# A change to a kernel

A Trainium2 kernel in Tile. Each change is traced through the code before it is run; then its result is given, and at the end why.

## The inputs

From the reference program:

~~~python
D_MODEL = 1024
BATCH = 1
SEQ = 512
DEPTH = 1
CHUNK = 64
N_META = 16
Q_BLOCK = 128
EPS = 1e-6
GLA_HEADS = 4
GLA_DK = 64
GLA_DV = 128
GLA_GATE_RANK = 16
GLA_TAU = 16.0
GLA_QK = GLA_HEADS * GLA_DK
GLA_VW = GLA_HEADS * GLA_DV
MLA_HEADS = 4
MLA_Q_RANK = 256
MLA_KV_RANK = 128
MLA_NOPE = 128
MLA_ROPE = 64
MLA_V = 128
MLA_OUT = MLA_HEADS * MLA_V
ROPE_BASE = 10000.0
D_MIX = GLA_VW + MLA_OUT
IN_WIDTHS = (GLA_QK, GLA_QK, GLA_VW, GLA_VW, GLA_GATE_RANK, MLA_Q_RANK, MLA_KV_RANK, MLA_ROPE)
D_IN = sum(IN_WIDTHS)
N_GROUPS = 8
EXPERTS_PER_GROUP = 8
N_EXPERTS = N_GROUPS * EXPERTS_PER_GROUP
TOP_K = 2
D_EXPERT = 512
MOE_BLOCK = 128
HG_HEADS = 8
HG_DK = 64
HG_DV = 64
HG_WIDTH = HG_HEADS * HG_DK
CONV_WIDTH = 512
CONV_K = 3
N_BRANCH = 2
PEER_HEADS = 8
PEER_NKEYS = 128
PEER_N = PEER_NKEYS * PEER_NKEYS
PEER_QDIM = 256
PEER_HALF = PEER_QDIM // 2
PEER_TOPK = 16
PEER_BLOCK = 128
IN_SPLITS = [HG_WIDTH] * 4 + [CONV_WIDTH] * 3 + [N_BRANCH * D_MODEL]
def setup_inputs(seed=0):
    out = dict(first_inputs(seed))
    for name, value in second_inputs(seed + 1).items():
        if name != "x":
            out[name + "_2"] = value
    return out
def setup_inputs(seed=0):
    import zlib
    import numpy as np
    out = dict(_drawn_inputs(seed))
    spreads = {}
    factors = {'mla_q_norm': 4.65,
     'mla_kv_norm': 3.791,
     'router_group_b': 11.61,
     'router_expert_b': 12.656,
     'hg_lb_logits_2': 4.142,
     'hg_out_norm_g_2': 12.171,
     'norm_final_g_2': 23.859,
     'gla_b_a': 3.236,
     'gla_out_norm': 6.238,
     'ffn_norm': 3.574,
     'norm_ffn_g_2': 10.805}
    for name, (base, spread) in spreads.items():
        noise = np.random.default_rng([zlib.crc32(name.encode()), seed]).standard_normal(out[name].shape)
        drawn = base * np.exp(spread * noise) if base else spread * noise
        out[name] = __import__('jax').numpy.asarray(drawn.astype(out[name].dtype))
    for name, factor in factors.items():
        out[name] = (out[name] * factor).astype(out[name].dtype)
    return out
~~~

## The kernel

This version passes the check below. Parts that the changes do not touch are left out, as marked.

~~~python
import math
from contextlib import ExitStack
from itertools import chain
import numpy as np
import concourse.bass as bass
import concourse.tile as tile
from concourse import mybir
from concourse._compat import with_exitstack
FT = mybir.dt.float32
FR = mybir.dt.float32r
BF = mybir.dt.bfloat16
F16 = mybir.dt.float16
I32 = mybir.dt.int32
U32 = mybir.dt.uint32
I8 = mybir.dt.int8
AF = mybir.ActivationFunctionType
OP = mybir.AluOpType
AX = mybir.AxisListType
PS = bass.MemoryType.PSUM
D = 1024
T = 512
NM = 16
L = T + NM
HL = L // 2
EPS = 1e-6
RING = 4
NEG = -1.0e30
_VECS = [("mix_norm", 8), ("gla_b_a", 2), ("gla_out_norm", 4), ("mla_q_norm", 2), ("mla_kv_norm", 1),
# ... lines 29 to 31 left out
VOFF = {}
# ... lines 33 to 36 left out
NV = _o
CONSTS = ["ident", "ones", "chunk_causal", "before", "blk4", "ones64"]
class K:
    pass
def _dbg(k, name, ap):
    if k.dbg is not None and name in k.dbg:
        k.nc.sync.dma_start(k.dbg[name], ap)
def split(k, pool, src, shape, tag, bufs, tags=None):
    nc = k.nc
    th, tl = tags or (tag + "h", tag + "l")
    hi = pool.tile(shape, FR, name=tag + "h", tag=th, bufs=bufs)
    lo = pool.tile(shape, FR, name=tag + "l", tag=tl, bufs=bufs)
    nc.scalar.activation(hi, src, AF.Copy)
    nc.vector.tensor_tensor(lo, src, hi.bitcast(FT), op=OP.subtract)
    return hi, lo
def mm3(k, outs, wh, wl, xh, xl, first=True, last=True):
    nc = k.nc
    kc = wh.shape[1]
    for c in range(kc):
        for n, (w, x) in enumerate(((wh, xh), (wh, xl), (wl, xh))):
            for o, s in outs:
                nc.tensor.matmul(o, w[:, c, :], x[:, c, s], start=first and c == 0 and n == 0,
                                 stop=last and c == kc - 1 and n == 2)
def phase_a(k):
# ... lines 61 to 64 left out
    with ExitStack() as ctx:
        sb = ctx.enter_context(tc.tile_pool(name="a_sb", bufs=1, reuse_waits="tile"))
        wk = ctx.enter_context(tc.tile_pool(name="a_wk", bufs=2, reuse_waits="tile"))
        pools = ctx.enter_context(ExitStack())
        ps = pools.enter_context(tc.tile_pool(name="a_ps", bufs=2, reuse_waits="tile", space=PS))
        def pm(n=1, parts=128):
            if n == 1:
                t = ps.tile([128, 512], FT, name="mm", tag="mm", bufs=4)
            else:
                t = ps.tile([128, 2, 512], FT, name="uu", tag="uu", bufs=2)
            return t
        gain = lambda n, c: k.vecs[:, VOFF[n] + c:VOFF[n] + c + 1]
        xg = [sb.tile([128, 8, L], FR, name=f"xg{i}", tag="big", bufs=2) for i in range(2)]
        xh, xl = xg
        rstd = sb.tile([128, L], FT, name="rstd")
        pss = pm(2)
        rope = sb.tile([128, 2, L], FT, name="rope")
        wa2 = sb.tile([80, 256], FT, name="wa2")
        nc.scalar.dma_start(wa2[64:80], I["w_a2"])
        rmask = sb.tile([128, L], FT, name="rmask")
# ... lines 85 to 87 left out
        mrow = sb.tile([1, 128], BF, name="mrow")
        nc.gpsimd.memset(mrow[:, 0:64], 1.0)
        nc.gpsimd.memset(mrow[:, 64:128], 0.0)
        nrow = sb.tile([1, 64], BF, name="nrow")
        nc.gpsimd.memset(nrow, NEG)
        for c in range(8):
# ... lines 94 to 97 left out
            sq = wk.tile([128, L], FT, name="sq", tag="t528", bufs=5)
# ... lines 99 to 102 left out
        sq = wk.tile([128, L], FT, name="sums", tag="t528", bufs=5)
# ... lines 104 to 109 left out
        rcol = sb.tile([128, 5], FT, name="rcol")
# ... lines 111 to 115 left out
        def wunit(w, c0, M, kc=8):
            return split(k, wk, w[:, :, c0:c0 + M], [128, kc, M], f"w{kc}", 2)
        def evac(dst, p, s=None):
            if s is None:
                nc.vector.tensor_tensor(dst.rearrange("p (a b) -> p a b", a=2), p[:dst.shape[0], :, :HL],
                                        r2[:dst.shape[0]], op=OP.mult)
            else:
                nc.vector.tensor_tensor(dst, p, rstd[:, s], op=OP.mult)
        def unit528(w, c0, M, dst):
            wh, wl = wunit(w, c0, M)
            p = pm(2)
            mm3(k, [(p[:M, i, :HL], s) for i, s in enumerate(halves)], wh, wl, xh, xl)
            evac(dst, p)
        def unit512(w, c0, dst):
            wh, wl = wunit(w, c0, 128)
            p = pm()
            mm3(k, [(p, X0)], wh, wl, xh, xl)
            evac(dst, p, X0)
        w = k.load(I["w_in0"], [128, 8, 208])
        nc.sync.dma_start(rope, I["rope"])
        X = sb.tile([80, L], FT, name="X")
        unit528(w, 128, 80, X)
        kv = sb.tile([128, L], FT, name="kv", tag="s2")
        unit528(w, 0, 128, kv)
        w = k.load(I["w_ink"], [128, 8, 256])
        kq = sb.tile([128, 4, L], FT, name="kq", tag="s10")
# ... lines 142 to 146 left out
        b = sb.tile([128, 2, L], FT, name="b", tag="s4")
        for c in range(2):
# ... lines 149 to 152 left out
            xa = wk.tile([128, L], FT, name="xa", tag="t528", bufs=5)
            e = wk.tile([128, L], FT, name="e", tag="t528", bufs=5)
            la = wk.tile([128, L], FT, name="la", tag="t528", bufs=5)
# ... lines 156 to 163 left out
        qz = sb.tile([128, 2, T], FT, name="qz")
# ... lines 165 to 170 left out
        dec = sb.tile([128, 2, 8], FT, name="dec")
        ke = sb.tile([128, 2, T], FT, name="ke")
        k2 = sb.tile([128, 2, L], FT, name="k2")
        for c in range(2):
            last = bx(c)[:, :, 63:64]
            nc.scalar.activation(dec[:, c], bx(c)[:, :, 63], AF.Exp, scale=1.0 / 16)
            eb = wk.tile([128, T], FT, name="eb", tag="t528", bufs=5)
            en = wk.tile([128, T], FT, name="en", tag="t528", bufs=5)
            el = wk.tile([128, L], FT, name="el", tag="t528", bufs=5)
# ... lines 180 to 187 left out
            nc.vector.tensor_tensor(ke[:, c], kz[:, c, X0], en, op=OP.mult)
            nc.vector.tensor_tensor(k2[:, c], kz[:, c], el, op=OP.mult)
        wv = [k.load(I["w_inv"][i], [128, 4, 512]) for i in range(2)]
        vz = sb.tile([128, 5, 512], FT, name="vz", tag="vz")
        pv = [pm() for _ in range(4)] + [pm(2)[:, 0]]
        for c in range(8):
            if c % 2 == 0:
                wh, wl = split(k, wk, wv[c // 4][:, c % 4:c % 4 + 2, :], [128, 2, 512], "w8", 2)
            for j in range(5):
                t0 = NM + 128 * j if j < 4 else 0
                for n, (x, w) in enumerate(((xh, wh), (xh, wl), (xl, wh))):
                    nc.tensor.matmul(pv[j], x[:, c, t0:t0 + 128], w[:, c % 2, :], start=c == 0 and n == 0,
                                     stop=c == 7 and n == 2)
        for j in range(5):
            pr = 128 if j < 4 else NM
            nc.scalar.activation(vz[:pr, j], pv[j][:pr], AF.Copy, scale=rcol[:pr, j:j + 1])
        def latent(z, n, cols, norm):
            kc = len(z)
            p = pm(2)
            sl = halves if cols == L else (slice(0, T),)
            for c in range(kc):
                sq = wk.tile([128, L], FT, name="sq2", tag="t528", bufs=5)
                nc.scalar.activation(sq[:, :cols], z[c], AF.Square)
                for i, s in enumerate(sl):
                    nc.tensor.matmul(p[:, i, :s.stop - s.start], k.ones, sq[:, s], start=c == 0, stop=c == kc - 1)
            rs = wk.tile([128, L], FT, name="rs", tag="t528", bufs=5)
            if cols == L:
                nc.scalar.activation(rs.rearrange("p (a b) -> p a b", a=2), p[:, :, :HL], AF.Sqrt,
                                     scale=1.0 / n, bias=k.eps)
            else:
                nc.scalar.activation(rs[:, :cols], p[:, 0], AF.Sqrt, scale=1.0 / n, bias=k.eps)
            nc.vector.reciprocal(rs[:, :cols], rs[:, :cols])
            hl = sb.tile([128, 2, kc, cols], FR, name=norm, tag="s5" if kc == 1 else "s8")
            hi, lo = hl[:, 0], hl[:, 1]
            for c in range(kc):
                y = wk.tile([128, L], FT, name="y", tag="t528", bufs=5)[:, :cols]
                nc.vector.scalar_tensor_tensor(y, z[c], gain(norm, c), rs[:, :cols], op0=OP.mult, op1=OP.mult)
                nc.scalar.activation(hi[:, c], y, AF.Copy)
                nc.vector.tensor_tensor(lo[:, c], y, hi[:, c].bitcast(FT), op=OP.subtract)
            return hi, lo
        kvh, kvl = latent([kv], 128, L, "mla_kv_norm")
        qlh, qll = latent([ql[:, 0], ql[:, 1]], 256, T, "mla_q_norm")
        _dbg(k, "qlh", qlh.bitcast(FT))
        _dbg(k, "qll", qll.bitcast(FT))
        k2t = sb.tile([128, 5, 256], FT, name="k2t")
        for j in range(5):
            t0, n = (NM + 128 * j, 128) if j < 4 else (0, NM)
            p = pm()
            for c in range(2):
                nc.tensor.transpose(p[:n, 128 * c:128 * c + 128], k2[:, c, t0:t0 + n], k.ident)
            nc.vector.tensor_copy(k2t[:n, j], p[:n, 0:256])
        S = sb.tile([128, 2, 8, 128], FT, name="S")
        p0 = pm()
        for c in range(2):
            pz = [pm(), pm()]
            at = lambda i: p0[:, 128 * c:128 * c + 128] if i == 0 else pz[(i - 1) % 2][:, (i - 1) // 2 * 128:][:, :128]
            for i in (0, 1, 3, 5, 7, 2, 4, 6):
                r0, r1, j = (0, NM, 4) if i == 0 else (64 * ((i - 1) % 2), 64 * ((i - 1) % 2) + 64, (i - 1) // 2)
                for a in range(2):
                    h = 2 * c + a
                    nc.tensor.matmul(at(i)[64 * a:64 * a + 64], k2t[r0:r1, j, 64 * h:64 * h + 64],
                                     vz[r0:r1, j, 128 * h:128 * h + 128], start=True, stop=True)
            nc.vector.tensor_copy(S[:, c, 0], at(0))
            for i in range(1, 8):
                nc.vector.scalar_tensor_tensor(S[:, c, i], S[:, c, i - 1], dec[:, c, i - 1:i], at(i),
                                               op0=OP.mult, op1=OP.add)
        sr = sb.tile([128, 4, T], FT, name="sr")
        for i in range(2):
            w = k.load(I["w_inr"][i], [128, 8, 256])
            for c in range(2):
                unit512(w, 128 * c, sr[:, 2 * i + c])
                nc.scalar.activation(sr[:, 2 * i + c], sr[:, 2 * i + c], AF.Silu)
        wkv = k.load(I["w_kvb"], [128, 1, 1024])
        wqb = k.load(I["w_qb"], [128, 2, 1024])
        qkn = sb.tile([128, 8, L], FT, name="qkn", tag="big", bufs=2)
        kn, qn = qkn[:, 0:4], qkn[:, 4:8, :T]
        vm = sb.tile([128, 5, 512], FT, name="vm", tag="s10")
        wh, wl = split(k, wk, wkv[:, :, 512:], [128, 1, 512], "w8", 2)
        for j in range(5):
            t0 = NM + 128 * j if j < 4 else 0
            p = pm()
            for n, (x, y) in enumerate(((kvh, wh), (kvh, wl), (kvl, wh))):
                nc.tensor.matmul(p, x[:, 0, t0:t0 + 128], y[:, 0], start=n == 0, stop=n == 2)
            pr = 128 if j < 4 else NM
            nc.scalar.activation(vm[:pr, j], p[:pr], AF.Copy)
        qr = sb.tile([128, 2, T], FT, name="qr", tag="s4")
        def query(u):
            wh, wl = split(k, wk, wqb[:, :, 128 * u:128 * u + 128], [128, 2, 128], "w8", 2)
            p = pm()
            mm3(k, [(p, slice(0, T))], wh, wl, qlh, qll)
            return p
        def mla_in(h):
            wh, wl = split(k, wk, wkv[:, :, 128 * h:128 * h + 128], [128, 1, 128], "w8", 2)
            p = pm(2)
            mm3(k, [(p[:, i, :HL], s) for i, s in enumerate(halves)], wh, wl, kvh, kvl)
            nc.scalar.activation(kn[:, h].rearrange("p (a b) -> p a b", a=2), p[:, :, :HL], AF.Copy)
            nc.vector.tensor_copy(qn[:, h], query(h))
            if h % 2 == 0:
                c = h // 2
                nc.vector.tensor_tensor(qr[:, c], query(4 + c), rope[:, 0, X0], op=OP.mult)
                t = wk.tile([128, T], FT, name="t", tag="t528", bufs=5)
                nc.vector.tensor_tensor(t, query(6 + c), rope[:, 1, X0], op=OP.mult)
                nc.vector.tensor_tensor(qr[:, c], qr[:, c], t, op=OP.add)
        mla_in(0)
        kr = sb.tile([128, L], FT, name="kr", tag="s2")
        t = wk.tile([128, L], FT, name="ts", tag="t528", bufs=5)
        nc.vector.tensor_copy(t[0:32], X[32:64])
        nc.vector.tensor_copy(t[32:64], X[0:32])
        nc.vector.tensor_tensor(kr[0:64], X[0:64], rope[0:64, 0], op=OP.mult)
        nc.vector.tensor_tensor(t[0:64], t[0:64], rope[0:64, 1], op=OP.mult)
        nc.vector.tensor_tensor(kr[0:64], kr[0:64], t[0:64], op=OP.add)
        nc.vector.tensor_copy(kr[64:128], kr[0:64])
        gy = sb.tile([128, 2, 4, T], FR, name="gy", tag="big", bufs=2)
        def gla(h):
            c, a = h // 2, h % 2
            rows = slice(64 * a, 64 * a + 64)
            p = pm()
            for j in range(4):
                s = slice(128 * j, 128 * j + 128)
                nc.tensor.matmul(p[:, s], ke[rows, c, s], qz[rows, c, s], start=True, stop=True)
            att = wk.tile([128, 4, 128], FT, name="att", tag="t528", bufs=5)
            nc.vector.tensor_tensor(att, p.rearrange("p (a b) -> p a b", a=4),
                                    k.cmask[:, None, :].to_broadcast([128, 4, 128]), op=OP.mult)
            po = pm()
            for j in range(4):
                nc.tensor.matmul(po[:, 128 * j:128 * j + 128], vz[:, j, 128 * h:128 * h + 128], att[:, j],
                                 start=True, stop=False, skip_group_check=True)
                for i in range(2):
                    s = slice(128 * j + 64 * i, 128 * j + 64 * i + 64)
                    nc.tensor.matmul(po[:, s], S[rows, c, 2 * j + i], qz[rows, c, s], start=False, stop=True,
                                     skip_group_check=True)
            sq = wk.tile([128, T], FT, name="sqo", tag="t528", bufs=5)
            nc.scalar.activation(sq, po, AF.Square)
            p2 = pm()
            nc.tensor.matmul(p2, k.ones, sq, start=True, stop=True)
            rs = wk.tile([128, T], FT, name="rso", tag="t528", bufs=5)
            nc.scalar.activation(rs, p2, AF.Sqrt, scale=1.0 / 128, bias=k.eps)
            nc.vector.reciprocal(rs, rs)
            y = wk.tile([128, T], FT, name="yo", tag="t528", bufs=5)
            nc.vector.tensor_tensor(y, po, rs, op=OP.mult)
            nc.vector.scalar_tensor_tensor(y, y, gain("gla_out_norm", h), sr[:, h], op0=OP.mult, op1=OP.mult)
            nc.scalar.activation(gy[:, 0, h], y, AF.Copy)
            nc.vector.tensor_tensor(gy[:, 1, h], y, gy[:, 0, h].bitcast(FT), op=OP.subtract)
        scale = 192.0 ** -0.5
        def mla_scores(h, j):
            a, c = h % 2, h // 2
            rows = slice(64 * a, 64 * a + 64)
            N = NM + 128 * (j + 1)
            q = slice(128 * j, 128 * j + 128)
            p = pm(2)
            parts = [(0, 0, N)] if N <= 512 else [(0, 0, HL), (1, HL, L)]
            for n, (i, a0, a1) in enumerate(parts):
                nc.tensor.matmul(p[:, i, :a1 - a0], qn[:, h, q], kn[:, h, a0:a1], start=True, stop=False,
                                 skip_group_check=True)
                nc.tensor.matmul(p[:, i, :a1 - a0], qr[rows, c, q], kr[rows, a0:a1], start=False,
                                 stop=False, skip_group_check=True)
            i, a0, a1 = parts[-1]
            nc.tensor.matmul(p[:, i, a1 - a0 - 64:a1 - a0], mrow, nrow, start=False, stop=True,
                             skip_group_check=True)
            np_ = len(parts)
            w_ = parts[0][2]
            src = p[:, :np_, :w_]
            mx = wk.tile([128, 4], FT, name="mx", bufs=4)
            nc.vector.tensor_reduce(mx[:, 0:1], src, axis=AX.XY, op=OP.max, negate=True)
            nc.vector.tensor_scalar(mx[:, 1:2], mx[:, 0:1], scale, None, op0=OP.mult)
            P = wk.tile([128, L], FT, name="P", tag="P", bufs=3)
            Pv = P[:, :N]
            nc.scalar.activation(Pv.rearrange("p (a b) -> p a b", a=np_), src, AF.Exp, scale=scale,
                                 bias=mx[:, 1:2], accum_out=mx[:, 2:3])
            nc.vector.reciprocal(mx[:, 3:4], mx[:, 2:3])
            nc.vector.tensor_scalar(Pv, Pv, mx[:, 3:4], None, op0=OP.mult)
            return P
        def mla_out(h, j, P, po):
            pt = pm()
            pt2 = pm()
            nc.tensor.transpose(pt2[:NM, 0:128], P[:, 0:NM], k.ident)
            for kt in range(j + 1):
                nc.tensor.transpose(pt[:, 128 * kt:128 * kt + 128], P[:, NM + 128 * kt:NM + 128 * kt + 128], k.ident)
            PT = wk.tile([128, 5, 128], FT, name="PT", tag="PT", bufs=2)
            nc.scalar.activation(PT[:, 0:j + 1], pt[:, 0:128 * (j + 1)].rearrange("p (a b) -> p a b", b=128), AF.Copy)
            nc.vector.tensor_copy(PT[:NM, 4], pt2[:NM, 0:128])
            o = po[:, 128 * j:128 * j + 128]
            e = slice(128 * h, 128 * h + 128)
            for kt in range(j + 1):
                nc.tensor.matmul(o, vm[:, kt, e], PT[:, kt], start=kt == 0, stop=False, skip_group_check=True)
            nc.tensor.matmul(o, vm[:NM, 4, e], PT[:NM, 4], start=False, stop=True, skip_group_check=True)
        wo = [k.load(I["w_out"][i], [128, 2, 1024]) for i in range(2)]
        def gla_out(u):
            o = slice(128 * u, 128 * u + 128)
            wh, wl = (wk.tile([128, 4, 128], FR, name=f"wo{n}", tag=f"w8{n}", bufs=2) for n in "hl")
            for i in range(2):
                c = slice(2 * i, 2 * i + 2)
                nc.scalar.activation(wh[:, c], wo[i][:, :, o], AF.Copy)
                nc.vector.tensor_tensor(wl[:, c], wo[i][:, :, o], wh[:, c].bitcast(FT), op=OP.subtract)
            p = pm()
            mm3(k, [(p, slice(0, T))], wh, wl, gy[:, 0], gy[:, 1])
            nc.vector.tensor_tensor(hT[:, u, X0], hT[:, u, X0], p, op=OP.add)
        Y = sb.tile([128, 4, T], FT, name="Y", tag="vz")
        steps = [(h, j) for h in range(4) for j in range(4)]
        ahead, Ps = 1, {}
        GA, GO = [0, 1, 2, 3], [5, 6, 8, 9, 11, 12, 14, 15]
        for i in range(len(steps) + ahead):
            if i < len(steps):
                Ps[i] = mla_scores(*steps[i])
                if i in GA:
                    gla(GA.index(i))
            if i >= ahead:
                h, j = steps[i - ahead]
                if j == 0:
                    po = ps.tile([128, 512], FT, name="mm", tag="mm", bufs=4)
                mla_out(h, j, Ps.pop(i - ahead), po)
                if j == 3:
                    nc.scalar.activation(Y[:, h], po, AF.Copy)
                if h < 3 and j == 0:
                    mla_in(h + 1)
                if i in GO:
                    gla_out(GO.index(i))
        pools.close()
        ps8 = ctx.enter_context(tc.tile_pool(name="a_ps8", bufs=1, reuse_waits="tile", space=PS))
        po = [ps8.tile([128, 512], FT, name=f"po{u}") for u in range(8)]
        for c in range(4):
            if c % 2 == 0:
                w = k.load(I["w_out"][2 + c // 2], [128, 2, 1024])
            wh, wl = split(k, wk, w[:, c % 2], [128, 1024], "w8", 2)
            yh, yl = split(k, wk, Y[:, c], [128, T], "ys", 5, ("t528", "t528"))
            for u in range(8):
                o = slice(128 * u, 128 * u + 128)
                for n, (a, y) in enumerate(((wh, yh), (wh, yl), (wl, yh))):
                    nc.tensor.matmul(po[u], a[:, o], y, start=c == 0 and n == 0, stop=c == 3 and n == 2)
        for u in range(8):
            nc.vector.tensor_tensor(hT[:, u, X0], hT[:, u, X0], po[u], op=OP.add)
        _dbg(k, "h1T", hT[:, :, X0])
def group_sums(k, p, c, sq, w=None):
    g = 32 * (c % 4)
    w = k.ones[:, 0:32] if w is None else w.to_broadcast([128, 32])
    k.nc.tensor.matmul(p[g:g + 32], w, sq, start=c < 4, stop=c >= 4, skip_group_check=True)
def group_cols(k, s, out):
    for j in range(T // 128):
        k.nc.tensor.matmul(out[:, j:j + 1], s[:, 128 * j:128 * j + 128], k.pick, start=True, stop=True)
def col_rsqrt(k, pool, v, tag, out=None):
    nc = k.nc
    tt, ts = nc.vector.tensor_tensor, nc.vector.tensor_scalar
    y, t = (pool.tile(list(v.shape), FT, name=f"{tag}{i}", bufs=1) for i in "yt")
    a = nc.scalar.activation(y, v, AF.Sqrt)
    nc.vector.reciprocal(y, y)
    tt(t, y, y, op=OP.mult)
    tt(t, t, v, op=OP.mult)
    ts(t, t, -0.5, 1.5, op0=OP.mult, op1=OP.add)
    out = y if out is None else out
    b = tt(out, y, t, op=OP.mult)
    k.behind = a.ins, b.ins
    return out
def col_rows(k, p, y):
    for j in range(T // 128):
        k.nc.tensor.matmul(p[:, 128 * j:128 * j + 128], y[:, j:j + 1].to_broadcast([128, 128]), k.ident,
                           start=True, stop=True)
def token_rstd(k, wk, ps, x, n, out, tag="sq"):
    nc = k.nc
    p = ps()
    for c in range(len(x)):
        sq = wk.tile([128, T], FT, name="sq", tag=tag, bufs=3)
        nc.scalar.activation(sq, x[c], AF.Square)
        nc.tensor.matmul(p, k.ones, sq, start=c == 0, stop=c == len(x) - 1)
    nc.scalar.activation(out, p, AF.Sqrt, scale=1.0 / n, bias=k.eps)
    nc.vector.reciprocal(out, out)
def phase_b(k):
    tc, nc, I = k.tc, k.nc, k.I
    G, E = 16, 64
    gain = lambda n, c: k.vecs[:, VOFF[n] + c:VOFF[n] + c + 1]
    hx = k.hT[:, :, NM:]
    with ExitStack() as ctx:
        sb = ctx.enter_context(tc.tile_pool(name="b_sb", bufs=1, reuse_waits="tile"))
        wk = ctx.enter_context(tc.tile_pool(name="b_wk", bufs=2, reuse_waits="tile"))
        ps = ctx.enter_context(tc.tile_pool(name="b_ps", bufs=1, reuse_waits="tile", space=PS))
        k.ring2 = (ctx.enter_context(tc.tile_pool(name="b_ring", bufs=10, reuse_waits="tile")), 10)
        def pm(tag="m", bufs=2):
            return ps.tile([128, 512], FT, name="p" + tag, tag=tag, bufs=bufs)
        iof = sb.tile([128, 64], FT, name="iof")
        nc.gpsimd.iota(iof, pattern=[[1, 64]], base=0, channel_multiplier=0, allow_small_or_imprecise_dtypes=True)
        tid = sb.tile([128, 1], FT, name="tid")
        nc.gpsimd.iota(tid, pattern=[[1, 1]], base=1, channel_multiplier=1, allow_small_or_imprecise_dtypes=True)
        io1 = sb.tile([128, T], FT, name="io1")
        nc.gpsimd.iota(io1, pattern=[[1, T]], base=1, channel_multiplier=0, allow_small_or_imprecise_dtypes=True)
        onb = sb.tile([128, 128], BF, name="onb")
        nc.vector.tensor_copy(onb, k.ones)
        trb = sb.tile([128, 128], BF, name="trb")
        nc.vector.tensor_copy(trb, k.before)
        wr = sb.tile([128, 8, 72], FT, name="wr", tag="wr")
        nc.scalar.dma_start(wr, I["w_router"])
        rb = sb.tile([128, 72], FT, name="rb")
        nc.scalar.dma_start(rb, I["router_bias"])
        tt, ts, stt = nc.vector.tensor_tensor, nc.vector.tensor_scalar, nc.vector.scalar_tensor_tensor
        act = nc.scalar.activation
        gb = k.vecs[:, VOFF["ffn_norm"]:VOFF["ffn_norm"] + 8, None].to_broadcast([128, 8, 72])
        tt(wr, wr, gb, op=OP.mult)
        sums = pm("g", 1)
        lgp = [pm(tag) for tag in "xxoo"]
        for n, tag in enumerate(("xs", "xs", "yh", "yl")):
            sq = wk.tile([128, 2, T], FT, name="sq", tag=tag, bufs=1 + (tag == "xs"))
            for c in (2 * n, 2 * n + 1):
                act(sq[:, c % 2], hx[:, c], AF.Square)
                group_sums(k, sums, c, sq[:, c % 2])
        flat = lambda name, dt=FT: wk.tile([128, T], dt, name=name, tag="u", bufs=8)
        sq = flat("sums")
        nc.vector.tensor_copy(sq, sums)
        pt = pm("g", 1)
        group_cols(k, sq, pt)
        v = sb.tile([128, 4], FT, name="v")
        ts(v, pt[:, 0:4], 1.0 / D, EPS, op0=OP.mult, op1=OP.add)
        rstd = col_rsqrt(k, sb, v, "rs")
        u3 = [sb.tile([128, 4, D], BF, name=f"u{n}") for n in range(3)]
        def rows(c4):
            for j in range(4):
                p = pm("m") if c4 or j < 2 else pm("r", 1)
                for c in range(4):
                    nc.tensor.transpose(p[:, 128 * c:128 * c + 128], hx[:, 4 * c4 + c, 128 * j:128 * j + 128], k.ident)
                a, b, c = (u[:, j, 512 * c4:512 * c4 + 512] for u in u3)
                r = flat("r")
                act(a, p, AF.Copy)
                tt(r, p, a, op=OP.subtract)
                act(b, r, AF.Copy)
                nc.gpsimd.tensor_tensor(c, r, b, op=OP.subtract)
        rows(0)
        for c in range(8):
            for j in range(4):
                nc.tensor.matmul(lgp[j][:, 0:72], hx[:, c, 128 * j:128 * j + 128], wr[:, c], start=c == 0, stop=c == 7)
        lt = sb.tile([128, 4, 72], FT, name="lt", tag="wr")
        for j in range(4):
            stt(lt[:, j], lgp[j][:, 0:72], rstd[:, j:j + 1], rb, op0=OP.mult, op1=OP.add)
        gl, el = lt[:, :, 0:8], lt[:, :, 8:72]
        sm = sb.tile([128, 24, 4], FT, name="sm")
        col = lambda i: sm[:, i]
        bc = lambda ap, n: ap[:, :, None].to_broadcast([128, 4, n])
        t8 = sb.tile([128, 4, 8], FT, name="t8")
        io8 = iof[:, None, 0:8].to_broadcast([128, 4, 8])
        io64 = iof[:, None, 0:64].to_broadcast([128, 4, 64])
        nc.vector.tensor_reduce(col(0), gl, axis=AX.X, op=OP.max)
        tt(t8, gl, bc(col(0), 8), op=OP.is_equal)
        stt(t8, t8, -64.0, io8, op0=OP.mult, op1=OP.add)
        nc.vector.tensor_reduce(col(1), t8, axis=AX.X, op=OP.min)
        ts(col(1), col(1), 64.0, None, op0=OP.add)
        t9 = sb.tile([128, 4, 8], FT, name="t9")
        tt(t9, io8, bc(col(1), 8), op=OP.not_equal)
        ml = sb.tile([128, 4, 64], FT, name="ml")
        m8 = sb.tile([128, 4, 8], FT, name="m8")
        i8 = sb.tile([128, 4, 8], U32, name="i8")
        for j in range(4):
            stt(ml[:, j].rearrange("p (a b) -> p a b", b=8), t9[:, j, :, None].to_broadcast([128, 8, 8]), NEG,
                el[:, j].rearrange("p (a b) -> p a b", b=8), op0=OP.mult, op1=OP.add)
            nc.vector.max(m8[:, j], ml[:, j])
            nc.vector.max_index(i8[:, j], m8[:, j], ml[:, j])
        e12 = sb.tile([128, 4, 2], FT, name="e12")
        nc.vector.tensor_copy(e12, i8[:, :, 0:2])
        o1 = sb.tile([128, 4, 64], FT, name="o1")
        o2 = sb.tile([128, 4, 64], FT, name="o2")
        tt(o1, io64, bc(e12[:, :, 0], 64), op=OP.is_equal)
        tt(o2, io64, bc(e12[:, :, 1], 64), op=OP.is_equal)
        mask = sb.tile([128, 4, 64], BF, name="mask")
        tt(mask, o1, o2, op=OP.add)
        pp = pm()
        for j in range(4):
            for jj in range(j + 1):
                nc.tensor.matmul(pp[:, 64 * j:64 * j + 64], trb if jj == j else onb, mask[:, jj],
                                 start=jj == 0, stop=jj == j)
        for j in range(4):
            nc.tensor.matmul(pp[:, 256:320], onb, mask[:, j], start=j == 0, stop=j == 3)
        place = sb.tile([128, 4, 64], FT, name="place")
        stt(place, pp[:, 0:256].rearrange("p (a b) -> p a b", a=4), 1.0, mask, op0=OP.add, op1=OP.mult)
        ts(place, place, -1.0, None, op0=OP.add)
        io32 = iof[:, None, 0:32].to_broadcast([128, 4, 32])
        aux = sb.tile([128, 4, G, 17], BF, name="aux")
        nri = sb.tile([1, 1], I32, name="nri")
        behind = []
        def gather(g, place=place, late=False):
            sg = wk.tile([128, 4, 4, 32], BF, name="sg", bufs=2)
            for j in range(4):
                behind.append(tt(sg[:, j], place[:, j, 4 * g:4 * g + 4, None].to_broadcast([128, 4, 32]), io32,
                                 op=OP.is_equal).ins)
            xs = wk.tile([128, 8, 128], FT, name="xs", bufs=2)
            def part(c4):
                p = pm("x", 2)
                for c in range(4):
                    o = slice(512 * c4 + 128 * c, 512 * c4 + 128 * c + 128)
                    for j in range(4):
                        for n, u in enumerate(u3):
                            nc.tensor.matmul(p[:, 128 * c:128 * c + 128], u[:, j, o], sg[:, j],
                                             start=j == 0 and n == 0, stop=j == 3 and n == 2)
                for c in range(4):
                    act(xs[:, 4 * c4 + c], p[:, 128 * c:128 * c + 128], AF.Copy, scale=gain("ffn_norm", 4 * c4 + c))
            def finish():
                part(1)
                pa = pm("m", 2)
                for j in range(4):
                    nc.tensor.matmul(pa[:, 0:17], sg[:, j], aux[:, j, g], start=j == 0, stop=j == 3)
                ga = wk.tile([128, 4], FT, name="ga", bufs=2)
                t = wk.tile([128, 17], FT, name="gt", bufs=2)
                nc.vector.tensor_copy(t, pa[:, 0:17])
                t3 = t[:, 0:12].rearrange("p (a b) -> p a b", a=3)
                stt(t3, t3, 1.0, k.blk4[:, None, :].to_broadcast([128, 3, 4]), op0=OP.mult, op1=OP.mult,
                    accum_out=ga[:, 0:1])
                tt(ga[:, 2:4], t[:, 12:15:2], t[:, 13:16:2], op=OP.add)
# ... lines 589 to 594 left out
        def experts(g, nxt, after=None, which=None, early=()):
# ... lines 596 to 626 left out
            yh = wk.tile([128, D], FR, name="yh", bufs=1)
            yl = wk.tile([128, D], FR, name="yl", bufs=1)
# ... lines 629 to 639 left out
        with tc.issue_after(behind[-1]):
# ... lines 641 to 654 left out
            rp = sb.tile([128, 3, 4], BF, name="rp")
            rest = sb.tile([128, 4], FT, name="rrest")
# ... lines 657 to 670 left out
            nr = sb.tile([128, 16], FT, name="nr")
# ... lines 672 to 682 left out
        rest = sb.tile([128, 4, 64], FT, name="rest", tag="ml")
# ... lines 684 to 691 left out
LEVELS = (1, 2, 4, 8, 16, 32)
def phase_c(k):
# ... lines 694 to 698 left out
    with ExitStack() as ctx:
        sb = ctx.enter_context(tc.tile_pool(name="c_sb", bufs=1, reuse_waits="tile"))
        wk = ctx.enter_context(tc.tile_pool(name="c_wk", bufs=2, reuse_waits="tile"))
        ps = ctx.enter_context(tc.tile_pool(name="c_ps", bufs=1, reuse_waits="tile", space=PS))
        k.ring2 = (ctx.enter_context(tc.tile_pool(name="c_ring", bufs=2, reuse_waits="tile")), 2)
        hg = ctx.enter_context(ExitStack())
        hp = hg.enter_context(tc.tile_pool(name="c_hg", bufs=2, reuse_waits="tile"))
        def pm(tag="m", bufs=4):
            return ps.tile([128, 512], FT, name="p" + tag, tag=tag, bufs=4)
        def tmp(name, shape=(128, T), dt=FT):
            return wk.tile(list(shape), dt, name=name, tag="t", bufs=5)
        xh, xl = [sb.tile([128, 8, T], FR, name=f"xg{i}", tag="big", bufs=2) for i in range(2)]
        gg = sb.tile([128, 2, 8], FT, name="gg")
# ... lines 712 to 727 left out
        rc = sb.tile([128, 3, 4], FT, name="rc")
# ... lines 729 to 734 left out
        r12 = sb.tile([128, 2, T], FT, name="r12")
# ... lines 736 to 744 left out
        lm = sb.tile([128, 1 + len(LEVELS), 64], I8, name="lm")
# ... lines 746 to 748 left out
        rmask = sb.tile([128, T], FT, name="rmask")
        nc.gpsimd.memset(rmask, 1.0)
        nc.gpsimd.memset(rmask.rearrange("p (a b) -> p a b", b=64)[:, :, 0:1], 0.0)
        lb = sb.tile([128, 6, 4], FT, name="lb")
# ... lines 753 to 762 left out
        def unit(name, i):
            if i % 2 == 0 or (name, i // 2) not in pieces:
                pieces[name, i // 2] = k.load(I["w2_" + name][i // 2], [128, 8, 256])
            w = pieces[name, i // 2]
            if i % 2:
                del pieces[name, i // 2]
            o = 128 * (i % 2)
            wh, wl = split(k, wk, w[:, :, o:o + 128], [128, 8, 128], "w8", 2)
            p = pm()
            mm3(k, [(p, slice(0, T))], wh, wl, xh, xl)
            return p
        v = hp.tile([128, 4, 512], FT, name="v", bufs=1)
# ... lines 775 to 786 left out
        ya = sb.tile([128, 4, T], FT, name="ya")
        yb = sb.tile([128, 4, T], FT, name="yb")
        def hg_in(i):
# ... lines 790 to 795 left out
            z["k"] = hp.tile([128, T], FT, name="k")
            ts(z["k"], f, -1.0, 1.0, op0=OP.mult, op1=OP.add)
            act(f, f, AF.Ln)
            z["b"] = hp.tile([128, T], FT, name="b")
            nc.vector.tensor_tensor_scan(z["b"], rmask, f, 0.0, op0=OP.mult, op1=OP.add)
            p = unit("hq", i)
            z["q"] = hp.tile([128, T], FT, name="q")
# ... lines 803 to 805 left out
            z["g"] = hp.tile([128, T], FT, name="g")
# ... lines 807 to 824 left out
        acc = hp.tile([128, 8, 128], FT, name="acc", bufs=1)
        kxs = [hp.tile([128, T], FT, name=f"kx{i}", bufs=1) for i in range(2)]
        qxs = [hp.tile([128, 2, T // 2], FT, name=f"qx{i}", bufs=1) for i in range(2)]
        for t in (acc, *kxs, *qxs):
            nc.gpsimd.memset(t, 0.0)
        def hg_core(i, z):
            q, kk, b = z["q"], z["k"], z["b"]
            last = c64(b)[:, :, 63:64]
            dec = hp.tile([128, 8], FT, name="dec")
            act(dec, c64(b)[:, :, 63], AF.Exp)
            k2 = hp.tile([128, T], FT, name="k2", bufs=1)
# ... lines 836 to 838 left out
            qe = hp.tile([128, T], FT, name="qe", bufs=1)
# ... lines 840 to 844 left out
            k2t = hp.tile([128, 4, 128], FT, name="k2t", bufs=1)
            act(k2t, p.rearrange("p (a b) -> p a b", a=4), AF.Copy)
            S = hp.tile([128, 8, 128], FT, name="S", bufs=1)
# ... lines 848 to 881 left out
            for n, m in enumerate(LEVELS):
# ... lines 883 to 885 left out
                d = hp.tile([128, T], FT, name="d")
# ... lines 887 to 923 left out
        mp = ctx.enter_context(tc.tile_pool(name="c_mp", bufs=1, reuse_waits="tile"))
        ah, al, bh, bl = (mp.tile([128, 4, T], FR, name=n) for n in ("ah", "al", "bh", "bl"))
        m = mp.tile([128, 8, T], FT, name="m")
# ... lines 927 to 930 left out
        def branch(name, u, h, l):
            if u % 4 == 0:
                pieces[name] = k.load(I["w2_" + name][u // 4], [128, 4, 512])
            o = 128 * (u % 4)
            wh, wl = split(k, wk, pieces[name][:, :, o:o + 128], [128, 4, 128], "w8", 2)
            p = pm("h", 4)
            mm3(k, [(p, slice(0, T))], wh, wl, h, l)
            return p
# ... lines 939 to 947 left out
        mh, ml = [sb.tile([128, 8, T], FR, name=f"m{i}", tag="big", bufs=2) for i in range(2)]
# ... lines 949 to 972 left out
def phase_d(k):
# ... lines 974 to 978 left out
    NJ, JG, TB, ND, NB = 128, 4, 32, 384, 3
    NG = ND // TB
    JS, G0, U0, RT, PE_ = 72, 16, 30, 2, 122
    with ExitStack() as ctx:
        dr = ctx.enter_context(tc.tile_pool(name="d_dram", bufs=1, space=bass.MemoryType.DRAM))
        sb = ctx.enter_context(tc.tile_pool(name="d_sb", bufs=1, reuse_waits="tile"))
        wk = ctx.enter_context(tc.tile_pool(name="d_wk", bufs=2, reuse_waits="tile"))
        pg = ctx.enter_context(tc.tile_pool(name="d_pg", bufs=2, reuse_waits="tile", space=PS))
        early = ctx.enter_context(ExitStack())
        ep = early.enter_context(tc.tile_pool(name="d_ep", bufs=1, reuse_waits="tile"))
        ps = early.enter_context(tc.tile_pool(name="d_ps", bufs=1, reuse_waits="tile", space=PS))
        def pm(tag="a", bufs=3):
            return (pg if tag == "g" else ps).tile([128, 512], FT, name="p" + tag, tag=tag, bufs=bufs)
        def tmp(name, n=T):
            return wk.tile([128, T], FT, name=name, tag="t", bufs=5)[:, :n]
        ek = ep.tile([128, 3584], FT, name="ek", tag="gs", bufs=2)
# ... lines 995 to 998 left out
        el = ep.tile([128, 4096], FT, name="el", tag="gs", bufs=2)
# ... lines 1000 to 1005 left out
        ioe = ep.tile([128, 128, 8], F16, name="ioe")
# ... lines 1007 to 1010 left out
        xh, xl = [sb.tile([128, 8, T], FR, name=f"xg{i}") for i in range(2)]
        ht = sb.tile([128, D], FT, name="ht")
# ... lines 1013 to 1023 left out
        gdr = dr.tile([NG, 128, NJ, TB], FT, name="gdr")
        stage = {}
        pieces = {}
        def u_chunk(j, dst):
            if j % 2 == 0:
                pieces["u"] = k.load(I["peer_u"][j // 2], [128, 2, 1024])
            w = pieces["u"][:, j % 2].rearrange("p (a b) -> p a b", a=8)
            with tc.high_priority(100):
                wh, wl = split(k, wk, w, [128, 8, 128], "w8", 3)
            pace[0] = wh[:, 0, 0:1].bitcast(FT)
            p = pm() if j < JS else pm("g", 2)
            mm3(k, [(p[:, :ND], slice(0, ND))], wh, wl, xh, xl)
            act(dst, p[:, :ND], AF.Gelu)
        def top16(vals, src, idx, n):
            nc.vector.max(vals[:, 0:8], src)
            nc.vector.max_index(idx[:, 0:8], vals[:, 0:8], src)
            r = ep.tile([128, 128], FT, name="rep", tag="rep", bufs=2)[:, :n]
            nc.vector.match_replace(r, vals[:, 0:8], src, -3.0e38)
            nc.vector.max(vals[:, 8:16], r)
            nc.vector.max_index(idx[:, 8:16], vals[:, 8:16], r)
        ia = sb.tile([128, 128], I32, name="ia")
        gg = sb.tile([128, 128], FT, name="gg")
        hk = ep.tile([128, 4, ND], F16, name="hk")
        def first(h):
            w = k.load(I["peer_wq"][h], [128, 8, 256])
            for side in range(2):
# ... lines 1050 to 1059 left out
                ix = ep.tile([128, 4, 16], U32, name="ix", bufs=2)
# ... lines 1061 to 1063 left out
        def second(j):
            top = ep.tile([128, 8, 16], FT, name="top", bufs=2)
            pos = ep.tile([128, 8, 16], U32, name="pos", bufs=2)
# ... lines 1067 to 1074 left out
            sm = ep.tile([128, 8], FT, name="sm", bufs=2)
# ... lines 1076 to 1082 left out
            px = ep.tile([128, 4, 128], U32, name="px", bufs=1)
# ... lines 1084 to 1088 left out
            pxf = ep.tile([128, 4, 128], F16, name="pxf", bufs=1)
            nc.vector.tensor_copy(pxf, px)
            ts(pxf[:, 2], pxf[:, 2], -12.0, None, op0=OP.add)
            pm64 = ep.tile([128, 128], I8, name="pm64", bufs=1)
# ... lines 1093 to 1095 left out
            res = ep.tile([128, 2, 128], FT, name="res", bufs=2)
# ... lines 1097 to 1107 left out
            if j == NB:
                nc.vector.tensor_copy(gg, gt)
                n = ep.tile([128, 128], FT, name="nn", bufs=1)
                stt(n, res[:, 0], 128.0, res[:, 1], op0=OP.mult, op1=OP.add)
                nc.vector.tensor_copy(ia, n)
            else:
# ... lines 1114 to 1119 left out
                g = ep.tile([128, 128], FT, name="g15", bufs=1)
# ... lines 1121 to 1124 left out
        def gates():
            for tb in range(NG):
                gs = ep.tile([128, NJ, TB], FT, name="gs", tag="gs", bufs=2)
                for t8 in range(TB // 8):
                    t0 = tb * TB + 8 * t8
                    c = lambda n: hk[:, n, None, t0:t0 + 8].to_broadcast([128, 128, 8])
                    o1, o2, o3 = (ep.tile([128, 128, 8], F16, name=f"o{n}", bufs=2) for n in range(3))
# ... lines 1132 to 1147 left out
        def residual(po, j, alone=False):
            for c in range(8):
                nc.tensor.matmul(po[c // 4][:, 128 * (c % 4):128 * (c % 4) + 128], hx[:, c, 128 * j:128 * j + 128],
                                 k.ident, start=alone, stop=alone, skip_group_check=True)
        def paced_rows():
            r = sb.tile([128, D], FT, name="rows", bufs=4)
            nc.gpsimd.tensor_copy(r[:, 0:1], pace[0])
            return r
        dots = sb.tile([128, 128], FT, name="dots")
        def gather(rows, n):
            r = paced_rows()
            nc.gpsimd.indirect_dma_start(out=r, out_offset=None, in_=rows,
                                         in_offset=bass.IndirectOffsetOnAxis(ap=ia[:, n:n + 1], axis=0))
            return r
        def gathered_u():
            for n in range(128):
                r = gather(I["peer_u_rows"], n)
                stt(r, r, 1.0, ht, op0=OP.mult, op1=OP.mult, accum_out=dots[:, n:n + 1])
                yield
            act(dots, dots, AF.Gelu)
            tt(dots, dots, gg, op=OP.mult)
        def gathered_v():
            acc = sb.tile([128, D], FT, name="acc")
# ... lines 1171 to 1182 left out
        def pull(g, n):
            for _ in range(n):
                if next(g, 0) == 0:
                    return False
            return True
        def routing():
            for j in (NB, 0, 1, 2):
                yield from second(j)
            yield from gates()
# ... lines 1192 to 1194 left out
        for n in range(JS):
            if n % JG == 0:
                st = stage[n // JG] = dr.tile([128, JG, ND], FT, name=f"st{n // JG}")
# ... lines 1198 to 1206 left out
        lp = ctx.enter_context(tc.tile_pool(name="d_lp", bufs=2, reuse_waits="tile"))
        po = ctx.enter_context(tc.tile_pool(name="d_po", bufs=1, reuse_waits="tile", space=PS))
        for j in range(NB):
            out[j] = [po.tile([128, 512], FT, name=f"o{j}{i}") for i in range(2)]
# ... lines 1211 to 1214 left out
        def ahead(i):
            if i < len(pairs):
                g, n2 = pairs[i]
                if n2 % JG == 0:
                    g4s[g] = lp.tile([128, NG, JG, TB], FT, name="g4", bufs=2)
                    nc.scalar.dma_start(g4s[g], gdr[:, :, JG * g:JG * g + JG].rearrange("b p j t -> p b j t"))
                    if g in stage:
                        gls[g] = lp.tile([128, JG, ND], FT, name="gl", bufs=2)
                        nc.scalar.dma_start(gls[g], stage[g])
                if g not in stage:
                    for n in (n2, n2 + 1):
                        ges[n] = lp.tile([128, ND], FT, name="ge", bufs=4)
                        u_chunk(n, ges[n])
        def add(steps):
            for t, n, wh, wl, vh, vl in steps:
                o = slice(128 * t, 128 * t + 128)
                for a, b in ((wh, vh), (wh, vl), (wl, vh)):
                    for i in range(2):
                        nc.tensor.matmul(out[t][i], a[:, o], b[:, 512 * i:512 * i + 512],
                                         start=n == 0 and a is wh and b is vh, stop=n == NJ - 1 and a is wl,
                                         skip_group_check=True)
                if n == 0:
                    residual(out[t], t)
        ahead(0)
        left = 256 - U0
        for i, (g, n2) in enumerate(pairs):
# ... lines 1241 to 1243 left out
            for j in range(2):
                n = n2 + j
                vh, vl = split(k, lp, vp[:, j], [128, D], "v", 2)
                W = tmp("W", ND)
# ... lines 1248 to 1262 left out
        gain_row = sb.tile([128, D], FT, name="ht")
        nc.scalar.dma_start(gain_row, I["final_gain"])
        for j in [NB] + list(range(NB)):
            y = sb.tile([128, D], FT, name="rows", bufs=4)
            ss = lp.tile([128, 4], FT, name="ss", bufs=4)
# ... lines 1268 to 1277 left out
def body(ctx, tc, I, out, dbg=None, phases="abcd"):
# ... lines 1279 to 1281 left out
    cp = ctx.enter_context(tc.tile_pool(name="consts", bufs=1))
    rg = ctx.enter_context(tc.tile_pool(name="ring", bufs=RING))
    k.ring2, k.nload = (None, 0), 0
    def load(src, shape, which=None):
        three = len(src.shape) == 3
        pool, n2 = k.ring2
        k.nload += 1
        pool = rg if which == 1 or which is None and k.nload % (RING + n2) >= n2 else pool
        t = pool.tile([128, 2048], FT, name="w", tag="w")
        n = math.prod(shape[1:])
        v = t[:, :n]
        v3 = v.rearrange("p (a b) -> p a b", a=shape[1]) if len(shape) == 3 else v
        nc.sync.dma_start(v3 if three else v, src)
        return v3
    k.load = load
    k.hT = cp.tile([128, 8, L], FT, name="hT")
    k.vecs = cp.tile([128, NV], FT, name="vecs")
# ... lines 1299 to 1301 left out
    cst = cp.tile([128, len(CONSTS), 128], FT, name="cst")
    nc.scalar.dma_start(cst, I["consts"])
    k.ident, k.ones, k.cmask, k.before, blk4, k.ones64 = (cst[:, i] for i in range(len(CONSTS)))
    k.blk4, k.pick = blk4[:, 0:4], blk4[:, 4:5]
    k.rcol = cp.tile([128, 2, 4], FT, name="rcol")
    k.eps = cp.tile([128, 1], FT, name="eps")
# ... lines 1308 to 1316 left out
def _fm(w):
    kk, n = w.shape
    return w.reshape(kk // 128, 128, n).transpose(1, 0, 2)
def _pieces(w, n=256):
    return np.ascontiguousarray(np.stack([_fm(w[:, i:i + n]).reshape(128, -1) for i in range(0, w.shape[1], n)]))
def _kpieces(w, kc=2):
    n = w.shape[1]
    return np.ascontiguousarray(w.reshape(-1, kc, 128, n).transpose(0, 2, 1, 3).reshape(-1, 128, kc * n))
def layout(inp):
    g = lambda n: np.asarray(inp[n])
    A = {}
# ... lines 1328 to 1393 left out
def kernel(**inputs):
# ... lines 1395 to 1398 left out
    for n, a in layout(inputs).items():
        arrays["in_" + n] = a
        I[n] = nc.dram_tensor("in_" + n, a.shape, mybir.dt.from_np(a.dtype), kind="ExternalInput").ap()
    out = nc.dram_tensor("out_0", (T, D), FT, kind="ExternalOutput").ap()
# ... lines 1403 to 1407 left out
~~~

## The check

Each version is built for the chip and then run in the instruction-level simulator with its race detector on. The run must end, and the outputs must be finite and agree with the reference within bounds. A version can fail by a data race, a semaphore race, a deadlock, NaN or inf, wrong values, a read of memory that it has not written, or a refusal by the build. The simulator fills memory that was never written with NaN and refuses most reads of bytes that still belong to an earlier tile. Tile gives a tile its slot at its first write; tiles of one tag take their slots in the order in which the code first writes them, while other ready work may be reordered; a deadlock over slots is found when the kernel is built. The race detector takes semaphore waits and drains, with what follows from them, as order. Queue order serves between TensorE's matmuls and transposes, except in the row-tile case below; on another engine it does not order a compute instruction's write after an earlier compute instruction's read, whatever the distance. It also counts as data races, when nothing orders them, two engines on one PSUM bank and 32-partition quadrant, reads included; two matmuls from different row tiles of one tiling mode into one bank and quadrant; and two Pool instructions in which different Q7 cores both read or both write the same 16 partitions, the cores being counted from each operand's start partition. A wait on an engine's compute instruction covers its earlier compute instructions. Most reads of SBUF or PSUM bytes last written under another tensor's name are refused, padding included.

## Change 1, to the kernel above

~~~diff
--- before.py
+++ after.py
@@ -385,7 +385,7 @@
         Y = sb.tile([128, 4, T], FT, name="Y", tag="vz")
         steps = [(h, j) for h in range(4) for j in range(4)]
         ahead, Ps = 1, {}
-        GA, GO = [0, 1, 2, 3], [5, 6, 8, 9, 11, 12, 14, 15]
+        GA, GO = [0, 1, 2, 3], [8,9,10,11,12, 13, 14, 15]
         for i in range(len(steps) + ahead):
             if i < len(steps):
                 Ps[i] = mla_scores(*steps[i])
~~~

### Trace

1. The diff has one hunk. `GO` changes from `[5, 6, 8, 9, 11, 12, 14, 15]` to `[8,9,10,11,12, 13, 14, 15]`. It decides at which `i` the call `gla_out(GO.index(i))` is made. Touched through that call: tags `w8h`/`w8l` (bufs 2), one PSUM `mm` slot (bufs 4), reads of `wo[0]`, `wo[1]` and `gy`, and a read-modify-write of `hT[:, u, X0]`.

2. Coverage of u. `gla_out` needs u = 0..7 once each. The new list has eight distinct entries, so `GO.index(8)` = 0, `GO.index(9)` = 1, and so on to `GO.index(15)` = 7. The loop runs `range(16 + 1)`, i = 0..16, so every entry is met once. The old list gave i=5 -> 0 and i=15 -> 7. Both produce all eight output column blocks, and no u is skipped or doubled.

3. Are the operands ready? `gy[:, 0, h]` and `gy[:, 1, h]` are written by `gla(h)` at i = 0..3 through `GA`. The first read now comes at i = 8, later than before. `wo` is loaded before the loop, and nothing in the loop calls `k.load`: `mla_in` uses `wkv` and `wqb`, and `mla_scores` and `mla_out` use none.

4. Do ring slots stay valid for longer? `load` hands out a tile from `rg` with `RING = 4`, and `ring2` is `(None, 0)` in this phase, so every load goes to `rg`. The last four loads before the loop are `wkv`, `wqb`, `wo[0]`, `wo[1]`, which fill the four slots. `wkv` is last read in `mla_in(3)`, called when h = 2, j = 0: step index 8, so i = 9. The next load is `w = k.load(I["w_out"][2 + c // 2], ...)` after `pools.close()`, at c = 0. It takes the slot of `wkv`, and the one at c = 2 takes that of `wqb`. All readers of both precede the new loads in code order, so no slot cycle arises.

5. Tag `w8h`/`w8l`, two slots each. Users in the loop are `mla_in(h + 1)` at i = 1, 5, 9 and `gla_out` at i = 8..15. At i = 9 the order is `mla_scores(2,1)`, `mla_out(2,0)`, `mla_in(3)`, then `gla_out(1)`. Within `mla_in(3)` there are two splits, one for `kn` and one in `query(3)`; since h = 3 is odd, the rope queries are not made. Each pair of tiles is consumed by its own `mm3` before the third allocation is written. `gla_out(0)` at i = 8 is also finished in code order before i = 9. Sizes: `[128, 4, 128]` FR is 2048 bytes, within the `[128, 8, 128]` tiles of the tag, so the tag's maximum is unchanged.

6. PSUM `mm`, four slots, with `uu` using 2 x 2 banks: 4 + 4 = 8 banks, unchanged. Is there a slot cycle with `po` held? `po` is first written in `mla_out(h, 0)` and last read by the `Y` copy at j = 3. Trip i = 8: `mla_scores(2,0)` uses `uu`; `mla_out(1,3)` allocates `pt` and `pt2` while `po` for h = 1 is live, which makes three slots; the `Y` copy releases `po`; `gla_out(0)` takes one and its `hT` add releases it. Trip i = 9: new `po`, `pt2`, `pt`, then `mla_in(3)`'s query, then `gla_out(1)`. First-write order is `pt2`, `pt`, `po`. With `po` held, three slots rotate, and each of the others has all its readers emitted before the next claim of its slot. Trip i = 10: `pt2`, `pt`, then `gla_out(2)`. Trip i = 15: `mla_out(3,2)` then `gla_out(7)`. If slots were reused in strict rotation the holder `po` would be the concern. From i = 9 to i = 12 the tiles between would be more than four, but the old trips i = 5..8 already write `pt`, `pt2`, two from `gla_out` and those of `mla_in(2)` with `po` held. The slot comes from the free pool, so any freed slot serves. Question closed.

7. Does `gla_out` at consecutive trips collide on `hT`? Each u writes its own columns `hT[:, u, X0]` on VectorE; the later `hT` add with `po[u]` reads and writes the same bytes on the same engine, and Tile tracks that read-after-write dependency. The last `gla_out` is at i = 15, ahead of that final add and of `pools.close()`.

8. `gy` is in tag `big` with bufs=2, as are `xg0`, `xg1` and `qkn`. Four tiles use two slots; `gy` is written in the GA trips and no later tile of the tag exists in phase A. The later first read harms nothing. `Y` shares tag `vz` with `vz`, whose last reader is `gla(3)` at i = 3. `Y[:, 0]` is written at i = 4, the first write, and the move does not affect it.

9. Values: each `hT` block receives the same sum of the same products. Accumulation in `mm3` opens with start on c = 0, n = 0 and closes at c = 3, n = 2 in a bank of its own. No rounding order changes.

10. Weighing: the change only delays independent work. The riskiest access is the `mm` slot claimed by `gla_out` while `po` is held; it closes with `nc.vector.tensor_tensor(hT[:, u, X0], hT[:, u, X0], p, op=OP.add)`, which frees the slot without waiting on anything later. The forecast is a pass.

Verdict before the run: it passes the check (chance of passing: 96 in 100).

### Result

The version passed the check.

## Why change 1 passed

A near version read memory that it had not written, or went out of bounds:

~~~text
RuntimeError: Attempt to read data for sbuf tensor gy_1043 (id: 121) accessed memory that's potentially conflicting with
  - xg0_82 (line 77, id: 11)
~~~

From that version to this one:

~~~diff
--- before.py
+++ after.py
@@ -386,5 +386,5 @@
         steps = [(h, j) for h in range(4) for j in range(4)]
         ahead, Ps = 1, {}
-        GA, GO = [0, 0, 1, 1], [4,5, 7, 8, 10, 11, 13, 14]
+        GA, GO = [0, 1, 2, 3], [8,9,10,11,12, 13, 14, 15]
         for i in range(len(steps) + ahead):
             if i < len(steps):
~~~

`gla_out(u)` runs `mm3(k, [(p, slice(0, T))], wh, wl, gy[:, 0], gy[:, 1])` over c = 0..3, so it needs all four heads of `gy`. Only `gla(h)` writes them, and the heads written depend on `gla(GA.index(i))`. With `GA = [0, 1, 2, 3]`, `GA.index(i)` equals i: heads 0 to 3 are written at i = 0..3, and the first `gla_out` comes at i = 8. The eight distinct entries of `GO` give u = 0..7 once each.

The near version had `GA = [0, 0, 1, 1]`. `index` returns the first match, so i = 0 gives head 0, i = 1 gives head 2, and `if i in GA` admits no other trip. Heads 1 and 3 were never written. `gla_out(0)` at i = 4 therefore read parts of `gy` that nothing had filled. `gy` shares tag `big`, bufs=2, with `xg0`, `xg1` and `qkn`, and the message names those bytes: `gy_1043` conflicting with `xg0_82`. Delaying `GO` alone would not have cured it; that combination is not run.

The deciding rule is the check's refusal of bytes that still belong to an earlier tile, and the message confirms it. The missing writes follow from the code.

On a chip. No chip run of this version is shown, and a pass in the simulator leaves that open.

The trace in hindsight. The forecast was right. Step 3 decided it: `gy` is written for h = 0..3 at i = 0..3 and first read at i = 8, where the earlier list had i = 5. Step 2 supports it with eight distinct `GO` entries. Recounted: the last read of `wkv` is at i = 9, the `po` of h = 1 is held over i = 5..8, and the first write of `Y` is at i = 4. Step 6 rested on slots coming from a free pool and partly on the older trips; the pass settles that the build finds no slot deadlock. Step 10 ranked the `mm` slot as riskiest, while the near run shows that coverage of `gy` was the sharper risk, already closed in step 3.

To carry over. When a schedule list is read through `list.index(i)`, check that its entries are distinct and reach every index, and that each producer trip precedes the first consumer trip that reads all of its parts.
